# A change to a kernel

A Trainium2 kernel in raw Bass. Each change is traced through the code before it is run; then its result is given, and at the end why.

## The inputs

From the reference program:

~~~python
D_MODEL = 1024
BATCH = 1
SEQ = 256
DEPTH = 1
D_MIX = D_MODEL
N_HEADS_A = 8
HEAD_DIM_A = 64
DIL_CONFIGS = ((128, 1), (512, 4), (2048, 16))
Q_BLOCK = 128
N_HEADS_B = 8
QK_NOPE = 64
QK_ROPE = 32
V_DIM = 64
Q_LORA = 384
KV_LORA = 256
ROPE_BASE = 10000.0
D_FF = 2816
CONV_WIDTH = 3
EPS = 1e-6
NEG = -1e30
WIDTH_A = N_HEADS_A * HEAD_DIM_A
WIDTH_B = N_HEADS_B * V_DIM
IN_SIZES = (WIDTH_A, WIDTH_A, WIDTH_A, Q_LORA, KV_LORA, QK_ROPE)
D_IN = sum(IN_SIZES)
SPLIT_POINTS = tuple(int(v) for v in np.cumsum(IN_SIZES)[:-1])
DEPTH_2 = 4
N_MIXERS = 3
GRID_W = 64
CONV_WIDTH_2 = 31
NAT_HEADS = 16
NAT_HEAD_DIM = D_MODEL // NAT_HEADS
NAT_MAX_KH = 8
NAT_KW = 16
RET_HEADS = 4
RET_KEY_DIM = D_MODEL // RET_HEADS
RET_VAL_DIM = 2 * RET_KEY_DIM
RET_CHUNK = 128
RET_ROPE_BASE = 10000.0
FFN_DIM = ((8 * D_MODEL // 3 + 127) // 128) * 128
FFN_CONV_WIDTH = 3
N_CONV_LAYERS = (DEPTH_2 + 2) // 3
N_NAT_LAYERS = (DEPTH_2 + 1) // 3
N_RET_LAYERS = DEPTH_2 // 3
def setup_inputs(seed=0):
    out = dict(first_inputs(seed))
    for name, value in second_inputs(seed + 1).items():
        if name != "x":
            out[name + "_2"] = value
    return out
def setup_inputs(seed=0):
    import zlib
    import numpy as np
    out = dict(_drawn_inputs(seed))
    spreads = {}
    factors = {'norm1_g_2': 3.119,
     'norm2_g_2': 2.817,
     'conv_b_in_2': 4.588,
     'conv_ln_g_2': 4.291,
     'conv_ln_b_2': 4.737,
     'nat_q_norm_g_2': 8.0,
     'nat_k_norm_g_2': 8.0,
     'nat_rpb_2': 27.493,
     'ret_gn_g_2': 23.667,
     'ffn_dw_b_2': 2.773}
    for name, (base, spread) in spreads.items():
        noise = np.random.default_rng([zlib.crc32(name.encode()), seed]).standard_normal(out[name].shape)
        drawn = base * np.exp(spread * noise) if base else spread * noise
        out[name] = __import__('jax').numpy.asarray(drawn.astype(out[name].dtype))
    for name, factor in factors.items():
        out[name] = (out[name] * factor).astype(out[name].dtype)
    return out
~~~

## The kernel

This version passes the check below. Parts that the changes do not touch are left out, as marked.

~~~python
import math
import numpy as np
import concourse.bass as bass
from concourse import mybir
from collections import Counter
from contextlib import ExitStack
F32 = mybir.dt.float32
F32R = mybir.dt.float32r
ACT = mybir.ActivationFunctionType
ALU = mybir.AluOpType
AX = mybir.AxisListType
P = 128
S = 256
# ... lines 14 to 17 left out
FF = 2816
FT = FF // P
# ... lines 20 to 27 left out
ROWS = S // GW
# ... lines 29 to 36 left out
GROUP = 256
# ... lines 38 to 50 left out
    at, off = {}, 0
# ... lines 52 to 56 left out
        at[name] = off
        off += n
    return at, off
def pre_gain(name, t):
    if name == "mix":
        return "norm_mix_pre", t
    if name == "ffn0":
        return "norm_ffn_pre", t
    if name.startswith("ffn"):
        return "norm2_g_2", DT * (int(name[3:]) - 1) + t
    return "norm1_g_2", DT * ("conv0", "nat", "ret", "conv1").index(name) + t
def const_layout():
    at, off = {}, 0
    for name, n in (("ident", P), ("ones", P), ("half_ones", P), ("rope_cos", S), ("rope_sin", S),
                    ("rot_cos", S), ("rot_sin", S), ("fwd", 2 * S), ("bwd", 2 * S)):
        at[name] = off
# ... lines 73 to 75 left out
    at, n = const_layout()
# ... lines 77 to 101 left out
        for at, part in ((0, re), (REST, im), (32, swapped_im), (32 + REST, swapped_re)):
# ... lines 103 to 133 left out
def window_bias(rpb):
    token = np.arange(S)
    col, row = token // ROWS, token % ROWS
    start = np.clip(col - KW // 2, 0, GW - KW)
    out = np.empty((P, NH, 2, P), np.float32)
    for b, first in enumerate(WINDOWS):
        q, key = np.arange(64 * b, 64 * b + 64)[:, None], np.arange(first, first + P)[None, :]
        inside = (col[key] >= start[q]) & (col[key] < start[q] + KW)
        at = np.clip(col[key] - col[q] + KW - 1, 0, 2 * KW - 2)
# ... lines 143 to 147 left out
    to = np.arange(S)
# ... lines 149 to 153 left out
def build_program(nc, wstream, x_in, turned_in, params_in, gains_in, consts_in, bias_in, window_in, taps_in, conv_rows_in,
# ... lines 155 to 171 left out
    with ExitStack() as ctx:
        def sb(name, shape, dt=F32):
            return ctx.enter_context(nc.sbuf_tensor(name, shape, dt))
        def sem(name):
            return ctx.enter_context(nc.semaphore(name))
        raw = sb("raw", [P, RING, CH])
# ... lines 178 to 185 stand in the diff
        sq = sb("sq", [P, 2, 2 * S])
        rs_v = sb("rs_v", [P, 2 * S])
        rs_y = sb("rs_y", [P, 2 * S])
        rs_t = sb("rs_t", [P, 2 * S])
        rs_row = sb("rs_row", [P, S])
        neg_max = sb("neg_max", [P, 4])
        z_inv = sb("z_inv", [P, 2, 2, 4])
# ... lines 193 to 199 left out
        tok_y = sb("tok_y", [P, 2])
        tok_t = sb("tok_t", [P, 2])
        tok_n = sb("tok_n", [P, 2])
        y_st = sb("y_st", [P, 2, 4, 6])
        unread = sb("unread", [P, 16])
        y_mv = sb("y_mv", [P, 2, 2])
        r_mv = sb("r_mv", [P, RH, 2, 2])
# ... lines 207 to 213 stand in the diff
        raw_full = [sem(f"raw_full{i}") for i in range(RING)]
        bias_full = [sem(f"bias_full{i}") for i in range(4)]
# ... lines 216 to 222 left out
        hi_done, lo_done, chunk_used = sem("hi_done"), sem("lo_done"), sem("chunk_used")
        x_ready = sem("x_ready")
# ... lines 225 to 231 stand in the diff
        ars_done, newton = sem("ars_done"), sem("newton")
        hn_done, hhi_done, hlo_done = sem("hn_done"), sem("hhi_done"), sem("hlo_done")
# ... lines 234 to 236 left out
        prod_done, uhi_done, ulo_done = sem("prod_done"), sem("uhi_done"), sem("ulo_done")
# ... lines 238 to 249 left out
        wave_step, wave_sum, wave_hi, wave_lo = sem("wave_step"), sem("wave_sum"), sem("wave_hi"), sem("wave_lo")
# ... lines 251 to 253 left out
        half_set, sq_hi_done, sq_lo_done = sem("half_set"), sem("sq_hi_done"), sem("sq_lo_done")
# ... lines 255 to 262 left out
        def pcol(name, i=0):
            return par[:, PA[name] + i:PA[name] + i + 1]
        def pair(view, t):
            return view[:, 2 * t:2 * t + 2, :].rearrange("p a b -> p (a b)")
        def x_piece(q):
            return x[:, q // 2, (q % 2) * 512:(q % 2 + 1) * 512]
        def sum_at(q):
# ... lines 270 to 275 stand in the diff
            return xs[:, q // 2, (q % 2) * 512:(q % 2 + 1) * 512]
        def halves(view):
            return view.rearrange("p (a b) -> p a b", a=2)
        def table(c, inverse, at):
            off = at * P + (DFT if inverse and widths[c] > DFT else 0)
            return w_hi[:, c % RING, off:off + P], w_lo[:, c % RING, off:off + P]
        def section(e):
            return ((0, 512), (512, 256), (768, 256))[e]
        def part_slots(e, t):
            return (slice(8 + 2 * t, 10 + 2 * t), slice(14 + t, 15 + t), slice(t, t + 1))[e]
        def wave_slots(e, b):
            return (slice(8 + 2 * b, 10 + 2 * b), slice(2 + b, 3 + b), slice(5 + b, 6 + b))[e]
        def glu_slot(g, t):
            return (8 + 2 * t, 9 + 2 * t, 14 + t, t)[g]
        def wave_bank(e, b):
            return bank[b if e == 2 else 3 + b]
        def y_bank_conv(e, t):
            return bank[(3 if e == 1 else 6) + t]
# ... lines 294 to 297 left out
        def by_column(view):
            return view.rearrange("p (r c) -> p c r", r=ROWS)
        def columns_of(view):
            return view.rearrange("p (c r) -> p c r", r=ROWS)
        def by_row_again(view):
            return view.rearrange("p (c r) -> p r c", r=ROWS)
        def rows_of(view):
# ... lines 305 to 315 stand in the diff
        def region(off, *dims):
            n = int(np.prod(dims))
            assert off + n <= ARENA, (off, n)
            v = arena[:, off:off + n]
            if len(dims) == 2:
                v = v.rearrange("p (a b) -> p a b", a=dims[0])
            return v
# ... lines 323 to 334 left out
        x_gains, x_turned = region(A0 + 4624, DT), region(A0 + 4624 + DT, DT, S)
        qk_n = region(A0, 16, S)
        v_n = region(A0 + 4096, 2, NH * VW)
        t_n = region(A0 + 6176, NH * S)
        v_w = region(A0 + 6176 + NH * S, 2, NH * VW)
        order_n = region(A0 + 6176 + NH * S, 4, P)
        lin = region(0, 2, 512)
# ... lines 342 to 347 stand in the diff
        y_conv = region(2560, 2, D)
        y_norm = region(0, 2, D)
        B0 = 4608
        spectra = region(B0, 2, D)
        h_conv = region(B0, DT, S)
        sp_rest = region(B0 + 2048, D)
        tap_table = region(B0 + 3072, P)
# ... lines 355 to 419 left out
        def _(pool):
# ... lines 421 to 472 left out
            for name in stages:
                c0 = first_chunk[name]
                if name == "mix":
# ... lines 476 to 479 left out
                    for h in range(HA):
                        if h == 2:
                            pool.wait_ge(hlo_done, DT + 5)
# ... lines 483 to 487 left out
                    pool.wait_ge(hlo_done, 2 * DT + 5)
# ... lines 489 to 492 left out
                if name.startswith("conv") and c0 == 0:
                    conv_tables(int(name[4:]))
                if name == "nat":
                    if c0 == 0:
                        bias_table()
                    for n in range(8):
# ... lines 499 to 505 stand in the diff
                    windows(0)
                    pool.wait_ge(evac_done, k["evac"] + 12)
# ... lines 508 to 510 left out
                if name.startswith("conv"):
                    k["conv"] += 1
                    pool.wait_ge(wave_lo, 9 * k["conv"])
                    low_parts(c0 + 10, 256, first_half=True)
                if name == "ret":
                    for c in range(8):
                        dst = (k_r if c % 2 else q_r)[:, 2 * (c // 2):2 * (c // 2) + 2, :]
                        a, b = rot[:, 2 * (c % 2), :], rot[:, 2 * (c % 2) + 1, :]
                        pool.wait_ge(rot_v, k["rot_v"] + 2 * c + 2)
                        nc.gpsimd.tensor_tensor(dst[:, 0, :], a[:, 0:S], b[:, S:2 * S], ALU.subtract).then_inc(rot_p, 1)
                        nc.gpsimd.tensor_tensor(dst[:, 1, :], b[:, 0:S], a[:, S:2 * S], ALU.add).then_inc(rot_p, 1)
# ... lines 522 to 533 left out
        def _(act):
# ... lines 535 to 580 left out
            def value_evac(c, dst, scaled=True, heads=None, func=ACT.Copy, banks=None, roots=tok_y):
                for j in range(2):
# ... lines 583 to 585 left out
                    else:
                        act.wait_ge(chunk_used, c + 2)
# ... lines 588 to 605 left out
            def x_squares(pieces):
                for n in pieces:
                    q = ORDER[n]
                    if k["x"]:
                        act.wait_ge(x_ready, k["x"] - 3 + n)
# ... lines 611 to 617 stand in the diff
                    for n in range(4):
                        k["turned"] += 1
                        act.wait_ge(turned, k["turned"])
                        for t in (2 * n, 2 * n + 1):
                            src, dst = turn_bank(n)[:, (t % 2) * S:(t % 2 + 1) * S], h_hi[:, t, :]
                            if columns:
                                src, dst = by_column(src), columns_of(dst)
                            nc.scalar.activation(dst, src, ACT.Identity, scale=gain(t)).then_inc(hhi_done, 1)
                else:
                    act.wait_ge(idle_set, 1)
                    tables_of(ACT.Abs_reciprocal_sqrt)
                    for t in range(DT):
                        if t % 2 == 0:
                            act.wait_ge(turned_full[t // 2], 16)
                        nc.scalar.activation(h_hi[:, t, :], x_turned[:, t, :], ACT.Identity, scale=x_gains[:, t:t + 1]).then_inc(hhi_done, 1)
                        if t % 2:
                            n = t // 2
                            quarter = slice(n * QUARTER, (n + 1) * QUARTER)
                            act.wait_ge(quarter_full[n] if n < 3 else raw_full[0], 16)
                            nc.scalar.activation(w_hi[:, 0, quarter], raw[:, 0, quarter], ACT.Copy).then_inc(half_hi if n < 3 else hi_done, 1)
                    for c in (1, 2):
                        act.wait_ge(first_half[c - 1], 16)
                        nc.scalar.activation(w_hi[:, c, 0:HALF], raw[:, c, 0:HALF], ACT.Copy).then_inc(half_hi, 1)
                        act.wait_ge(raw_full[c], 16)
                        nc.scalar.activation(w_hi[:, c, HALF:CH], raw[:, c, HALF:CH], ACT.Copy).then_inc(hi_done, 1)
                    x_squares((0, 1))
                x_squares((2, 3))
                token_root()
                split_hi(c0 + 2 if c0 else RING)
                if then:
                    then()
                if not by_row:
# ... lines 650 to 656 stand in the diff
            def post(c):
                tables_of(ACT.Abs_reciprocal_sqrt)
                for n, q in enumerate(ORDER):
                    if n < 3:
                        act.wait_ge(sum_ready, k["whole"] + n + 1)
                    else:
                        act.wait_ge(chunk_used, c + 1)
                    nc.scalar.activation(xs_piece(q), bank[DOWN0 + q][:, :], ACT.Square, accum_out=sum_at(q)).then_inc(piece_sq, 1)
                token_root()
            def attention(turned_groups, gain, extra, dve_copies=(), last_values=None, keys=S):
                g0 = k["heads"]
                for g in range(g0, g0 + 17):
                    n = g - g0
                    if n < 16:
# ... lines 671 to 673 left out
                        for j in range(2):
                            i = 2 * (g % 2) + j
                            view = sc_buf[:, g % 3, j * keys:(j + 1) * keys]
                            src = view if has_bias(g) else bank[g % 2][:, j * keys:(j + 1) * keys]
# ... lines 678 to 692 left out
            def turned_hi(group, gain):
                k["y_turned"] += 1
                act.wait_ge(y_turned, k["y_turned"])
                src = y_bank(group, 1)
# ... lines 697 to 710 left out
            def ffn(index, c0):
                T0 = k["ffn"] * FT
                pb = PA["ffn_dw"] + index * FT * 8
                def centre(t, a):
                    act.wait_ge(up_ready, t + (T0 + 1))
                    if not isinstance(t, int) or t >= 2:
                        act.wait_ge(prod_done, t + (T0 - 1))
                    for w in range(2):
                        def tap(n):
                            return par[:, bass.ds(t * 8 + (pb + 4 * w + n), 1)]
                        nc.scalar.activation(lin[:, a, w * S:(w + 1) * S], up_n[:, a, w * S:(w + 1) * S],
                                             ACT.Identity, bias=tap(3), scale=tap(1)).then_inc(lin_done, 1)
                def gelu(t, a):
                    act.wait_ge(taps_done, t * 4 + (4 * T0 + 3))
                    nc.scalar.activation(lin[:, a, 0:S], lin[:, a, 0:S], ACT.Gelu_apprx_tanh).then_inc(gelu_done, 1)
                def loop_split(i, a):
                    c = c0 + 1 + a
# ... lines 728 to 744 stand in the diff
                c0 = first_chunk[name]
                def decay_functions():
                    nc.scalar.activation(dec[:, 0, :], par[:, PA["ret_log2_inv_decay_2"]:PA["ret_log2_inv_decay_2"] + 8],
                                         ACT.Exp, scale=-math.log(2.0)).then_inc(dec_a, 1)
                    act.wait_ge(dec_v, 1)
                    nc.scalar.activation(dec[:, 2, :], dec[:, 1, :], ACT.Ln).then_inc(dec_a, 1)
# ... lines 751 to 757 stand in the diff
                            split_hi(c0 + c + 2)
                        if c == 6:
# ... lines 760 to 777 left out
                    for c in range(9, 15):
                        split_hi(c0 + c + 2)
                        if c >= 11:
                            dst, src = (q_b, k_b)[c // 13], bank[(c0 + c) % 3]
                            act.wait_ge(chunk_used, c0 + c + 1)
# ... lines 783 to 800 left out
                    for n in range(2):
                        k["y_turned"] += 1
                        act.wait_ge(y_turned, k["y_turned"])
                        for t in range(2):
                            nc.scalar.activation(h_hi[:, 4 + 2 * n + t, :], bank[n][:, t * S:(t + 1) * S], ACT.Identity,
                                                 scale=pcol("out_norm_b", 2 * n + t)).then_inc(hhi_done, 1)
# ... lines 807 to 813 left out
                elif name.startswith("conv"):
# ... lines 815 to 817 left out
                    def tap_spectra(half):
                        cols = slice(512 * half, 512 * half + 512)
                        for b, dst in enumerate((spectra[:, 0, cols], spectra[:, 1, cols], sp_rest[:, cols])):
                            act.wait_ge(taps_turned, 6 * (k["conv"] - 1) + 3 * half + b + 1)
                            nc.scalar.activation(dst, bank[5 + b][:, :], ACT.Copy).then_inc(spectrum, 1)
# ... lines 823 to 826 left out
                    def parts(g):
                        for t in range(2):
                            act.wait_ge(glu_done, u0 + 2 * g + t + 1)
                            nc.scalar.activation(h_hi[:, glu_slot(g, t), :], glu_out[:, t, :], ACT.Copy).then_inc(part_hi, 1)
                    def wave_parts(e):
                        first, n = section(e)
# ... lines 833 to 839 stand in the diff
                            act.wait_ge(unwaved, 2 * (k["conv"] - 1) + e + 1)
                        else:
                            act.wait_ge(first_unwaved, k["conv"])
                        for t in range(1 + (e < 2)):
                            ins = nc.scalar.activation(y_conv[:, t, first:first + n], y_bank_conv(e, t)[:, 0:n], ACT.Copy)
                        ins.then_inc(y_out, 1)
                    def y_evac_last():
                        first, n = section(2)
                        act.wait_ge(y_stats, 3 * k["conv"])
                        nc.scalar.activation(y_conv[:, 1, first:first + n], y_bank_conv(2, 1)[:, 0:n], ACT.Copy).then_inc(y_last, 1)
# ... lines 850 to 880 left out
                    for t in range(8):
# ... lines 882 to 890 left out
                        nc.scalar.activation(h_hi[:, t, :], h, ACT.Copy).then_inc(hhi_done, 1)
# ... lines 892 to 897 left out
                elif name == "nat":
                    nc.scalar.activation(half_ones_r, cc("half_ones", P), ACT.Copy).then_inc(half_set, 1)
                    for c in range(12):
                        if 0 < c < 11:
                            split_hi(c0 + c + 2)
                        if c < 8:
                            evac(c0 + c, pair(qk_n, c), bank[(c0 + c) % 3][:, :])
# ... lines 905 to 911 stand in the diff
                            act.wait_ge(tok_kept, 1)
                            value_evac(c0 + 8, v_n, heads=0, banks=value_banks(name, 8), roots=tok_n)
# ... lines 914 to 919 left out
                elif name == "ret":
# ... lines 921 to 939 left out
                    def head_parts(h):
                        for n in range(2):
                            act.wait_ge(ret_turned, 2 * h + n + 1)
                            for t in range(2):
                                slot = 4 * h + 2 * n + t
# ... lines 945 to 962 left out
        def _(dve):
# ... lines 964 to 1196 left out
            def turned_lo(group, gain):
                src = y_bank(group, 1)
# ... lines 1199 to 1201 left out
                for t in range(2):
                    part, slot = src[:, t * S:(t + 1) * S], 2 * group + t
                    if gain is None:
                        ins = nc.vector.tensor_tensor(rows_of(h_lo[:, slot, :]), by_row_again(part), rows_of(h_hi[:, slot, :].bitcast(F32)), ALU.subtract)
                    else:
                        ins = nc.vector.scalar_tensor_tensor(h_lo[:, slot, :], part, gain(slot), h_hi[:, slot, :].bitcast(F32),
                                                             ALU.mult, ALU.subtract)
                    ins.then_inc(hlo_done, 1)
# ... lines 1210 to 1220 stand in the diff
                        w = n % 2
                        src, dst = up_n[:, a, w * S:(w + 1) * S], lin[:, a, w * S:(w + 1) * S]
                        if n < 2:
                            dve.wait_ge(lin_done, t * 2 + (2 * T0 + 2))
                            o, i_, tap = dst[:, 1:S], src[:, 0:S - 1], 0
                        else:
                            dve.wait_ge(taps_done, t * 4 + (4 * T0 + n - 1))
                            o, i_, tap = dst[:, 0:S - 1], src[:, 1:S], 2
                        nc.vector.scalar_tensor_tensor(o, i_, par[:, bass.ds(t * 8 + (pb + 4 * w + tap), 1)], o,
                                                       ALU.mult, ALU.add).then_inc(taps_done, 1)
                def gated_value(t, a):
                    dve.wait_ge(gelu_done, t + (T0 + 1))
                    dve.wait_ge(taps_done, t * 4 + (4 * T0 + 4))
# ... lines 1234 to 1249 stand in the diff
                    dve.wait_ge(hi_done, i * 3 + (c + 1))
# ... lines 1251 to 1282 stand in the diff
            for name in stages:
                c0 = first_chunk[name]
                def gain(t, name=name):
                    return pcol(*pre_gain(name, t))
                if name == "mix":
# ... lines 1288 to 1311 left out
                    def turned_products(i):
                        src = bank[(c0 + 9 + i) % 3]
# ... lines 1314 to 1388 left out
                elif name.startswith("conv"):
# ... lines 1390 to 1403 left out
                    def gated_parts(g):
# ... lines 1405 to 1410 left out
                        for t in range(2):
                            slot = glu_slot(g, t)
# ... lines 1413 to 1415 left out
                    def products(e):
# ... lines 1417 to 1425 left out
                        else:
                            dve.wait_ge(waved, 2 * (k["conv"] - 1) + e)
                        if e == 0:
                            dve.wait_ge(spectrum, 6 * k["conv"])
                            dve.wait_ge(newton, k["newton"])
                        else:
                            dve.wait_ge(wave_lo, 3 * (e0 + e))
# ... lines 1433 to 1436 left out
                        nc.vector.tensor_tensor(wave[:, 0, 0:n], a, b, ALU.subtract).then_inc(wave_sum, 1)
# ... lines 1438 to 1441 left out
                        nc.vector.tensor_tensor(wave[:, 1, 0:n], c, d, ALU.add).then_inc(wave_sum, 1)
# ... lines 1443 to 1451 left out
                                 .then_inc(rest_table, 1)
                    def wave_parts(e):
# ... lines 1454 to 1463 stand in the diff
                        for t in halves_:
                            for at in range(first, first + n, GROUP):
                                src = y_conv[:, t, at:at + GROUP]
                                if (e, t) == (2, 1):
                                    dve.wait_ge(chunk_used, c0 + 10)
                                    src = y_bank_conv(e, t)[:, 0:n]
# ... lines 1470 to 1472 left out
                    dve.wait_ge(conv_loaded, 112 * k["conv"])
# ... lines 1474 to 1553 left out
                elif name == "ret":
# ... lines 1555 to 1639 left out
                    def head_parts(h):
                        for n in range(2):
# ... lines 1642 to 1644 left out
                            for t in range(2):
                                slot = 4 * h + 2 * n + t
# ... lines 1647 to 1678 left out
        def _(pe):
            k = Counter()
            ones, half_ones, ident = cc("ones", P), cc("half_ones", P), cc("ident", P)
# ... lines 1682 to 1688 left out
                            last = nc.tensor.transpose(turn_bank(n)[:, at:at + P], x[:, j, t * P:(t + 1) * P], ident)
                    last.then_inc(turned, 1)
# ... lines 1691 to 1706 stand in the diff
            def h_parts(t, a=0, n=S):
                return h_hi[:, t, a:a + n], h_lo[:, t, a:a + n]
            def feature_chunk(c, h0=0, n_k=8, n_m=2, wait_h=None, free=None, between=None):
                if free:
                    pe.wait_ge(*free)
                if c >= RING:
                    pe.wait_ge(lo_done, c + 1)
                steps = [(m, t) for m in range(n_m) for t in range(n_k)]
                if wait_h is not None:
                    steps = [(m, t) for t in range(n_k) for m in range(n_m)]
                for m, t in steps:
                    if wait_h is not None and m == 0:
                        pe.wait_ge(hlo_done, wait_h + t + 1)
                    if c == 0 and m == 0 and t % 2 == 0:
                        pe.wait_ge(*((half_lo, t // 2 + 1) if t < 6 else (lo_done, 1)))
                    if c in (1, 2) and t == 0:
                        pe.wait_ge(*((lo_done, c + 1) if m else (half_lo, c + 3)))
                    last = product(up_bank(c)[:, m * S:(m + 1) * S], weights(c, (m * n_k + t if c else 2 * t + m) * P), h_parts(h0 + t),
                                   (m, t) == (0, 0), t == n_k - 1, skip_group_check=True)
                    if between and (m, t) == (1, 2):
                        between()
                last.then_inc(chunk_used, 1)
            def token_chunk(c, second, h0=0, n_k=4, free=None, wait_h=None, banks=None):
                pe.wait_ge(lo_done, c + 1)
                for j in range(2):
                    if not second and free and free[j]:
                        pe.wait_ge(*free[j])
                    dst = banks[j][:, :] if banks else bank[(c - second + j) % 3][:, :]
# ... lines 1735 to 1745 left out
            def sums(sources, matrix=None, width=S, start=True, stop=True):
# ... lines 1747 to 1804 left out
            def attention(scores, values, turned_groups):
# ... lines 1806 to 1824 left out
                def value(g):
# ... lines 1826 to 1829 left out
                    if h == 0 and g - g0 >= 8:
                        pe.wait_ge(hlo_done, k["hlo"] + (g - g0) // 2 - 2)
# ... lines 1832 to 1848 left out
            def turn_outputs(group, dst, ready):
                pe.wait_ge(*ready)
                for t in range(2):
                    for j in range(2):
                        at = (2 * group + t) * P
                        last = nc.tensor.transpose(dst[:, t * S + j * P:t * S + (j + 1) * P], y_tok[:, j, at:at + P], ident)
# ... lines 1855 to 1881 stand in the diff
                k["ffn"] += 1
            pe.wait_ge(idle_set, 1)
            for _ in range(14):
                last = nc.tensor.matmul(bank[7][:, 0:P], hn[:, 0, 0:P], hn[:, 0, 0:P], start=True, stop=True)
            last.then_inc(idle_used, 1)
            for name in stages:
# ... lines 1888 to 1895 left out
                if name == "mix":
                    for c in range(9):
# ... lines 1898 to 1900 left out
                        else:
                            feature_chunk(c0 + c, wait_h=k["hlo"] if c == 0 else None, free=free,
                                          between=root_row if c == 2 else None)
# ... lines 1904 to 1946 left out
                elif name.startswith("conv"):
                    k["conv"] += 1
                    u0, e0 = 8 * (k["conv"] - 1), 3 * (k["conv"] - 1)
                    def tap_spectra(half):
                        if half:
                            pe.wait_ge(spectrum, 6 * (k["conv"] - 1) + 3)
# ... lines 1953 to 1956 left out
                    def transform(e, c):
                        _, n = section(e)
                        pe.wait_ge(lo_done, c + 1)
                        if e == 1:
# ... lines 1961 to 1970 stand in the diff
                        pe.wait_ge(lo_done, c + 1)
                        pe.wait_ge(wave_lo, 3 * (e0 + e) + 3)
                        if e == 2:
                            pe.wait_ge(y_out, e0 + 1)
# ... lines 1975 to 1984 stand in the diff
                    def w_in(n, c):
                        g = n // 2
                        free = [(biased_v, u0 + 2 * g - 2) if g >= 2 else None, (biased_v, u0 + 2 * g - 1) if g else None]
                        token_chunk(c0 + c, n % 2, free=free, wait_h=k["hlo"] if g == 0 else None,
                                    banks=(glu_bank(g, 0), glu_bank(g, 1)))
                    pe.wait_ge(conv_loaded, 112 * k["conv"])
# ... lines 1991 to 2009 left out
                    pe.wait_ge(spectrum, 6 * k["conv"])
                    for n in range(4):
                        pe.wait_ge(y_normal, 8 * (k["conv"] - 1) + 2 * n + 2)
# ... lines 2013 to 2018 left out
                    k["hlo"] += 8
                elif name == "nat":
                    def split_sum(n):
                        hi, lo = sq_parts(k["sq"])
                        k["sq"] += 1
                        if k["stat"]:
# ... lines 2025 to 2032 stand in the diff
                        pe.wait_ge(order_loaded, 16)
                        for j in range(2):
# ... lines 2035 to 2087 left out
                    for c in range(12):
                        free = (evac_done, e0 + c - 2) if c >= 3 else None
                        if c < 8:
                            feature_chunk(c0 + c, wait_h=k["hlo"] if c == 0 else None, free=free,
                                          between={1: root_columns, 2: lambda: split_sum(0)}.get(c))
# ... lines 2093 to 2178 left out
    at = 0
    def put(*blocks):
        nonlocal at
        flat = np.concatenate([b.reshape(P, -1) for b in blocks], 1)
# ... lines 2183 to 2192 left out
        flat = split_columns(w, cols)
# ... lines 2194 to 2261 left out
    at, n = param_layout()
# ... lines 2263 to 2276 left out
    both = np.concatenate([taps, bias], 1).transpose(0, 3, 2, 1, 4)
# ... lines 2278 to 2311 left out
~~~

## The check

Each version is built for the chip and then run in the instruction-level simulator with its race detector on. The run must end, and the outputs must be finite and agree with the reference within bounds. A version can fail by a data race, a semaphore race, a deadlock, NaN or inf, wrong values, a read of memory that it has not written, or a refusal by the build. The simulator fills memory that was never written with NaN and refuses most reads of bytes that still belong to an earlier tile.

## Change 1, to the kernel above

~~~diff
--- before.py
+++ after.py
@@ -178,8 +178,8 @@
         w_hi = sb("w_hi", [P, RING, CH], F32R)
         w_lo = sb("w_lo", [P, RING, CH], F32R)
         x = sb("x", [P, 2, D])
-        h_hi = sb("h_hi", [P, 16, S], F32R)
-        h_lo = sb("h_lo", [P, 16, S], F32R)
+        h_both = sb("h_both", [P, 16, 2, S], F32R)
+        h_hi, h_lo = h_both[:, :, 0, :], h_both[:, :, 1, :]
         par = sb("par", [P, NP_])
         cst = sb("cst", [P, NC_])
         hn = sb("hn", [P, 2, S])
@@ -207,7 +207,8 @@
         r_v, r_y, r_t, r_b = (sb(n, [P, RH, 2]) for n in ("r_v", "r_y", "r_t", "r_b"))
         ARENA = 16960
         arena = sb("arena", [P, ARENA])
-        bank = [ctx.enter_context(nc.psum_tensor(f"bank{i}", [P, 512], F32)) for i in range(8)]
+        psum = ctx.enter_context(nc.psum_tensor("bank", [P, 8, 512], F32))
+        bank = [psum[:, (i + 1) % 8, :] for i in range(8)]
         stat = bank[7]
         DOWN0 = 3
         ORDER = (0, 2, 1, 3)
@@ -225,7 +226,7 @@
         gain_loaded = sem("gain_loaded")
         piece_sq, v_ready, turned = sem("piece_sq"), sem("v_ready"), sem("turned")
         root_diag, row_sum, row_done = sem("root_diag"), sem("row_sum"), sem("row_done")
-        up_ready = sem("up_ready")
+        up_low, up_sum, up_ready = sem("up_low"), sem("up_sum"), sem("up_ready")
         wide_half = sem("wide_half")
         evac_v = sem("evac_v")
         sq_done, sum_done, stat_read = sem("sq_done"), sem("sum_done"), sem("stat_read")
@@ -270,6 +271,10 @@
             return ss[:, 2 * (q % 2) + q // 2:2 * (q % 2) + q // 2 + 1]
         def up_bank(c):
             return bank[3] if c == RING else bank[c % 3]
+        def up_banks(a):
+            return psum[:, 2 * a:2 * a + 2, :]
+        def row_bank(name):
+            return bank[DOWN0] if name.startswith("ffn") else stat
         def turn_bank(n):
             return bank[DOWN0 + ORDER[n]]
         def xs_piece(q):
@@ -305,11 +310,13 @@
             return view.rearrange("p (r c) -> p r c", r=ROWS)
         def window_values(h, b):
             return (v_n[:, 0, :], v_w[:, 0, :], v_w[:, 1, :], v_n[:, 1, :])[b][:, h * VW:(h + 1) * VW]
+        def by_slot(view):
+            return view.rearrange("p (a b) -> p a b", b=S)
         def flat(view):
             return view.rearrange("p a b -> p (a b)")
         def sq_parts(g):
             at = slice(8 + 2 * (g % 2), 10 + 2 * (g % 2))
-            return flat(h_hi[:, at, :]), flat(h_lo[:, at, :])
+            return h_hi[:, at, :], h_lo[:, at, :]
         half_ones_r = h_hi[:, 12, 0:P]
         def turn_bank_conv(n):
             return bank[(0, 1, 2, 7)[n]]
@@ -342,6 +349,7 @@
         up_n = region(1536, 2, 512)
         u32 = region(1024, 2, S)
         xs = region(2560, 2, D)
+        up_l = region(2560, 2, 512)
         glu_in = region(0, 2, 512)
         glu_out = region(1024, 2, GROUP)
         wave = region(1536, 2, 512)
@@ -499,7 +507,7 @@
                         g = k["sq"]
                         hi, lo = sq_parts(g)
                         pool.wait_ge(sq_hi_done, n + 1)
-                        nc.gpsimd.tensor_tensor(lo, sq[:, g % 2, :], hi.bitcast(F32), ALU.subtract).then_inc(sq_lo_done, 1)
+                        nc.gpsimd.tensor_tensor(lo, halves(sq[:, g % 2, :]), hi.bitcast(F32), ALU.subtract).then_inc(sq_lo_done, 1)
                         k["sq"] += 1
                     pool.wait_ge(ones_set, 6)
                     pool.wait_ge(evac_done, k["evac"] + 10)
@@ -611,7 +619,7 @@
                     else:
                         act.wait_ge(x_loaded, 16)
                     nc.scalar.activation(xs_piece(q), x_piece(q), ACT.Square, accum_out=sum_at(q)).then_inc(piece_sq, 1)
-            def prenorm(c0, gain, by_row=True, then=None, columns=False):
+            def prenorm(c0, gain, by_row=True, then=None, columns=False, row=stat):
                 if c0:
                     split_hi(c0 + 1, second=True)
                     x_squares((0, 1))
@@ -650,7 +658,7 @@
                     return
                 k["row"] += 1
                 act.wait_ge(row_sum, k["row"])
-                src, dst = stat[:, 0:S], rs_row[:, :]
+                src, dst = row[:, 0:S], rs_row[:, :]
                 if columns:
                     src, dst = by_column(src), columns_of(dst)
                 nc.scalar.activation(dst, src, ACT.Copy).then_inc(row_done, 1)
@@ -728,17 +736,37 @@
                     act.wait_ge(raw_full[c % RING], i * 16 + 16 * (c // RING + 1))
                     act.wait_ge(chunk_used, i * 3 + (c - RING + 1))
                     nc.scalar.activation(w_hi[:, c % RING, :], raw[:, c % RING, :], ACT.Copy).then_inc(hi_done, 1)
+                def low_sums(t, a, used):
+                    act.wait_ge(chunk_used, used)
+                    if not isinstance(t, int) or t >= 2:
+                        act.wait_ge(up_sum, t + (T0 - 1))
+                    nc.scalar.activation(halves(up_l[:, a, :]), up_banks(a)[:, :, S:2 * S], ACT.Copy).then_inc(up_low, 1)
+                def high_part(t, slot, used=None):
+                    act.wait_ge(prod_done, t + (T0 + 1))
+                    if used is not None:
+                        act.wait_ge(chunk_used, used)
+                    nc.scalar.activation(h_hi[:, slot, :], u32[:, slot % 2, :], ACT.Copy).then_inc(uhi_done, 1)
+                low_sums(0, 0, c0 + 1)
                 centre(0, 0)
+                low_sums(1, 1, c0 + 2)
                 split_hi(c0 + 3)
                 centre(1, 1)
                 gelu(0, 0)
                 gelu(1, 1)
                 with act.Fori(1, FT // 2) as i:
+                    high_part(i * 2 + (-2), 8, i * 3 + (c0 - 1))
                     loop_split(i, 0)
-                    for a in range(2):
-                        centre(i * 2 + a, a)
-                        loop_split(i, 1 + a)
-                        gelu(i * 2 + a, a)
+                    high_part(i * 2 + (-1), 9, i * 3 + (c0 - 1))
+                    low_sums(i * 2, 0, i * 3 + c0)
+                    centre(i * 2, 0)
+                    loop_split(i, 1)
+                    low_sums(i * 2 + 1, 1, i * 3 + (c0 + 1))
+                    gelu(i * 2, 0)
+                    centre(i * 2 + 1, 1)
+                    loop_split(i, 2)
+                    gelu(i * 2 + 1, 1)
+                high_part(FT - 2, 10)
+                high_part(FT - 1, 11)
                 split_hi(c0 + 34)
                 k["ffn"] += 1
             for name in stages:
@@ -751,7 +779,7 @@
                 then = decay_functions if name == "ret" else None
                 if name.startswith(("ffn", "conv")):
                     then = lambda: tables_of(ACT.Silu)
-                prenorm(c0, lambda t: pcol(*pre_gain(name, t)), not name.startswith("conv"), then, name == "nat")
+                prenorm(c0, lambda t: pcol(*pre_gain(name, t)), not name.startswith("conv"), then, name == "nat", row_bank(name))
                 if name == "mix":
                     for c in range(9):
                         if c not in (0, 1, 4, 5):
@@ -833,7 +861,7 @@
                         for b in range(3):
                             act.wait_ge(wave_sum, 3 * (e0 + e) + b + 1)
                             src = wave[:, b, 0:n] if b < 2 else wave_rest[0:64, first:first + n]
-                            nc.scalar.activation(flat(h_hi[0:src.shape[0], wave_slots(e, b), :]), src, ACT.Copy).then_inc(wave_hi, 1)
+                            nc.scalar.activation(h_hi[0:src.shape[0], wave_slots(e, b), :], by_slot(src), ACT.Copy).then_inc(wave_hi, 1)
                     def y_evac_conv(e):
                         first, n = section(e)
                         if e < 2:
@@ -905,7 +933,7 @@
                             squares([(pair(qk_n, c), 512, evac_done, k["evac"])])
                             g = k["sq"] - 1
                             act.wait_ge(sq_done, g + 1)
-                            nc.scalar.activation(sq_parts(g)[0], sq[:, g % 2, :], ACT.Copy).then_inc(sq_hi_done, 1)
+                            nc.scalar.activation(sq_parts(g)[0], halves(sq[:, g % 2, :]), ACT.Copy).then_inc(sq_hi_done, 1)
                         if 1 <= c <= 8:
                             inv_sqrt(512)
                         if c == 9:
@@ -1210,11 +1238,14 @@
             def ffn(index, c0, gain):
                 T0 = k["ffn"] * FT
                 pb = PA["ffn_dw"] + index * FT * 8
-                def up_norm(t, a, bank_, used):
-                    dve.wait_ge(chunk_used, used)
+                def up_norm(t, a):
+                    dve.wait_ge(up_low, t + (T0 + 1))
                     if not isinstance(t, int) or t >= 2:
                         dve.wait_ge(taps_done, t * 4 + (4 * T0 - 4))
-                    nc.vector.tensor_tensor(halves(up_n[:, a, :]), halves(bank[bank_][:, :]),
+                    nc.vector.tensor_tensor(halves(up_n[:, a, :]), up_banks(a)[:, :, 0:S], halves(up_l[:, a, :]), ALU.add)\
+                             .then_inc(up_sum, 1)
+                    dve.wait_ge(up_sum, t + (T0 + 1))
+                    nc.vector.tensor_tensor(halves(up_n[:, a, :]), halves(up_n[:, a, :]),
                                             rs_row[:, :].unsqueeze(1).broadcast_to([P, 2, S]), ALU.mult).then_inc(up_ready, 1)
                 def taps(t, a):
                     for n in range(4):
@@ -1234,16 +1265,9 @@
                     if not isinstance(t, int) or t >= 2:
                         dve.wait_ge(ulo_done, t + (T0 - 1))
                     nc.vector.tensor_tensor(u32[:, a, :], lin[:, a, 0:S], lin[:, a, S:2 * S], ALU.mult).then_inc(prod_done, 1)
-                def parts(t, a, d_used=None):
-                    dve.wait_ge(prod_done, t + (T0 + 1))
-                    slot = 8 + a
-                    if d_used is None:
-                        slot = 10 + a
-                    else:
-                        dve.wait_ge(chunk_used, d_used)
-                    nc.vector.tensor_copy(h_hi[:, slot, :], u32[:, a, :]).then_inc(uhi_done, 1)
+                def low_part(t, slot):
                     dve.wait_ge(uhi_done, t + (T0 + 1))
-                    nc.vector.tensor_tensor(h_lo[:, slot, :], u32[:, a, :], h_hi[:, slot, :].bitcast(F32), ALU.subtract)\
+                    nc.vector.tensor_tensor(h_lo[:, slot, :], u32[:, slot % 2, :], h_hi[:, slot, :].bitcast(F32), ALU.subtract)\
                              .then_inc(ulo_done, 1)
                 def loop_split(i, a):
                     c = c0 + 1 + a
@@ -1251,32 +1275,31 @@
                     nc.vector.tensor_tensor(w_lo[:, c % RING, :], raw[:, c % RING, :], w_hi[:, c % RING, :].bitcast(F32),
                                             ALU.subtract).then_inc(lo_done, 1)
                 prenorm(gain, c0)
-                up_norm(0, 0, c0 % 3, c0 + 1)
-                up_norm(1, 1, (c0 + 1) % 3, c0 + 2)
+                up_norm(0, 0)
+                up_norm(1, 1)
                 taps(0, 0)
                 split_lo(c0 + 3)
                 taps(1, 1)
                 gated_value(0, 0)
                 def two_tiles(i):
-                    used = i * 3 + (c0 - 1)
-                    parts(i * 2 + (-2), 0, used)
                     if not isinstance(i, int):
                         loop_split(i, -1)
+                    gated_value(i * 2 + (-1), 1)
+                    low_part(i * 2 + (-2), 8)
+                    low_part(i * 2 + (-1), 9)
+                    up_norm(i * 2, 0)
                     loop_split(i, 0)
-                    up_norm(i * 2, 0, (c0 + 2) % 3, i * 3 + c0)
-                    gated_value(i * 2 + (-1), 1)
-                    parts(i * 2 + (-1), 1, used)
                     taps(i * 2, 0)
-                    up_norm(i * 2 + 1, 1, (c0 + 3) % 3, i * 3 + (c0 + 1))
+                    up_norm(i * 2 + 1, 1)
                     loop_split(i, 1)
                     gated_value(i * 2, 0)
                     taps(i * 2 + 1, 1)
                 two_tiles(1)
                 with dve.Fori(2, FT // 2) as i:
                     two_tiles(i)
-                parts(FT - 2, 0)
                 gated_value(FT - 1, 1)
-                parts(FT - 1, 1)
+                low_part(FT - 2, 10)
+                low_part(FT - 1, 11)
                 split_lo(c0 + 33)
                 split_lo(c0 + 34)
                 k["ffn"] += 1
@@ -1454,10 +1477,10 @@
                         first, n = section(e)
                         for b in range(3):
                             src = wave[:, b, 0:n] if b < 2 else wave_rest[0:32, first:first + n]
-                            hi = flat(h_hi[0:src.shape[0], wave_slots(e, b), :]).bitcast(F32)
-                            lo = flat(h_lo[:, wave_slots(e, b), :] if b < 2 else h_hi[64:96, wave_slots(e, b), :])
+                            hi = h_hi[0:src.shape[0], wave_slots(e, b), :].bitcast(F32)
+                            lo = h_lo[:, wave_slots(e, b), :] if b < 2 else h_hi[64:96, wave_slots(e, b), :]
                             dve.wait_ge(wave_hi, 3 * (e0 + e) + b + 1)
-                            nc.vector.tensor_tensor(lo, src, hi, ALU.subtract).then_inc(wave_lo, 1)
+                            nc.vector.tensor_tensor(lo, by_slot(src), hi, ALU.subtract).then_inc(wave_lo, 1)
                     def stats(e, halves_=(0, 1)):
                         first, n = section(e)
                         dve.wait_ge(y_out, e0 + e + 1)
@@ -1691,16 +1714,19 @@
             def keep_busy(n, unused):
                 for _ in range(n):
                     nc.tensor.transpose(unused[:, 0:P], ident, ident)
-            def root_row():
+            def root_row(dst=stat):
                 k["row"] += 1
                 pe.wait_ge(root_diag, 2 * k["row"])
                 if k["stat"]:
                     pe.wait_ge(stat_read, k["stat"])
-                nc.tensor.matmul(stat[:, 0:S], ones, hn[:, 0, :], start=True, stop=True).then_inc(row_sum, 1)
+                nc.tensor.matmul(dst[:, 0:S], ones, hn[:, 0, :], start=True, stop=True).then_inc(row_sum, 1)
             def product(dst, w_parts, x_parts, start, stop, **kw):
                 nc.tensor.matmul(dst, w_parts[0], x_parts[0], start=start, stop=False, **kw)
                 nc.tensor.matmul(dst, w_parts[1], x_parts[0], start=False, stop=False, **kw)
                 return nc.tensor.matmul(dst, w_parts[0], x_parts[1], start=False, stop=stop, **kw)
+            def section_product(dst, w_parts, slots, start, stop):
+                x_parts = h_hi[:, slots, :], h_lo[:, slots, :]
+                return product(by_slot(dst), w_parts, x_parts, start, stop, skip_group_check=True)
             def weights(c, at, n=P):
                 s = c % RING
                 return w_hi[:, s, at:at + n], w_lo[:, s, at:at + n]
@@ -1855,27 +1881,32 @@
                 last.then_inc(y_turned, 1)
             def ffn(c0):
                 T0 = k["ffn"] * FT
-                def up(t, c, slot_c, between=None):
+                def up(t, a, c, slot_c, wait_h=None, between=None):
                     pe.wait_ge(lo_done, c + 1)
-                    if not isinstance(t, int) or t >= 3:
-                        pe.wait_ge(up_ready, t + (T0 - 1))
-                    for m in range(2):
-                        for kt in range(8):
-                            last = product(bank[slot_c % 3][:, m * S:(m + 1) * S], weights(slot_c, (8 * m + kt) * P),
-                                           h_parts(kt), kt == 0, kt == 7)
-                            if between and (m, kt) == (1, 2):
-                                between()
+                    if not isinstance(t, int) or t >= 2:
+                        pe.wait_ge(up_sum, t + (T0 - 1))
+                    steps = [(m, kt) for m in range(2) for kt in range(8)]
+                    if wait_h is not None:
+                        steps = [(m, kt) for kt in range(8) for m in range(2)]
+                    for m, kt in steps:
+                        if wait_h is not None and m == 0:
+                            pe.wait_ge(hlo_done, wait_h + kt + 1)
+                        w, dst = weights(slot_c, (8 * m + kt) * P), up_banks(a)[:, m, :]
+                        nc.tensor.matmul(halves(dst), w[0], h_both[:, kt, :, :], start=kt == 0, stop=kt == 7, skip_group_check=True)
+                        last = nc.tensor.matmul(dst[:, 0:S], w[1], h_hi[:, kt, :], start=False, stop=kt == 7, skip_group_check=True)
+                        if between and (m, kt) == (1, 2):
+                            between()
                     last.then_inc(chunk_used, 1)
                 def down(i, c, slot_c, first=False, last_=False):
                     down_chunk(c, slot_c, 10 if last_ else 8, first, last_, [(ulo_done, i * 2 + (T0 + 1 + a)) for a in range(2)])
-                feature_chunk(c0, wait_h=k["hlo"])
-                up(1, c0 + 1, c0 + 1, root_row)
-                up(2, c0 + 2, c0 + 2)
-                up(3, c0 + 3, c0 + 3)
+                up(0, 0, c0, c0, wait_h=k["hlo"])
+                up(1, 1, c0 + 1, c0 + 1, between=lambda: root_row(bank[DOWN0]))
+                up(2, 0, c0 + 2, c0 + 2)
+                up(3, 1, c0 + 3, c0 + 3)
                 down(0, c0 + 4, c0 + 4, first=True)
                 with pe.Fori(2, FT // 2) as i:
                     for a in range(2):
-                        up(i * 2 + a, i * 3 + (c0 - 1 + a), c0 + 2 + a)
+                        up(i * 2 + a, a, i * 3 + (c0 - 1 + a), c0 + 2 + a)
                     down(i - 1, i * 3 + (c0 + 1), c0 + 4)
                 down(FT // 2 - 1, c0 + 32, c0 + 32, last_=True)
                 k["hlo"] += 8
@@ -1961,10 +1992,8 @@
                             pe.wait_ge(wave_sum, 3 * e0 + 3)
                         for t in range(2):
                             pe.wait_ge(part_lo, u0 + 2 * (1, 2, 3)[e] + t + 1)
-                            x_parts = flat(h_hi[:, part_slots(e, t), :]), flat(h_lo[:, part_slots(e, t), :])
                             for b in range(3):
-                                last = product(wave_bank(e, b)[:, 0:n], table(c, False, 3 * t + b), x_parts, t == 0, t == 1,
-                                               skip_group_check=True)
+                                last = section_product(wave_bank(e, b)[:, 0:n], table(c, False, 3 * t + b), part_slots(e, t), t == 0, t == 1)
                         last.then_inc(waved if e else chunk_used, 1)
                     def inverse(e, c):
                         _, n = section(e)
@@ -1975,10 +2004,9 @@
                         pe.wait_ge(rest_table, k["conv"])
                         for t in range(2):
                             for b in range(2):
-                                v_parts = flat(h_hi[:, wave_slots(e, b), :]), flat(h_lo[:, wave_slots(e, b), :])
-                                product(y_bank_conv(e, t)[:, 0:n], table(c, True, 2 * b + t), v_parts, b == 0, False)
-                            last = nc.tensor.matmul(y_bank_conv(e, t)[:, 0:n], table(c, True, 4 + t)[0][0:96, :],
-                                                    flat(h_hi[0:96, wave_slots(e, 2), :]), start=False, stop=True)
+                                section_product(y_bank_conv(e, t)[:, 0:n], table(c, True, 2 * b + t), wave_slots(e, b), b == 0, False)
+                            last = nc.tensor.matmul(by_slot(y_bank_conv(e, t)[:, 0:n]), table(c, True, 4 + t)[0][0:96, :],
+                                                    h_hi[0:96, wave_slots(e, 2), :], start=False, stop=True, skip_group_check=True)
                             if (e, t) == (2, 0):
                                 last.then_inc(first_unwaved, 1)
                         last.then_inc(unwaved if e < 2 else chunk_used, 1)
@@ -2025,8 +2053,8 @@
                             pe.wait_ge(stat_read, k["stat"])
                         pe.wait_ge(half_set, 1)
                         pe.wait_ge(sq_lo_done, n + 1)
-                        nc.tensor.matmul(stat[:, 0:2 * S], half_ones_r, hi, start=True, stop=False)
-                        nc.tensor.matmul(stat[:, 0:2 * S], half_ones_r, lo, start=False, stop=True).then_inc(sum_done, 1)
+                        nc.tensor.matmul(halves(stat[:, 0:2 * S]), half_ones_r, hi, start=True, stop=False)
+                        nc.tensor.matmul(halves(stat[:, 0:2 * S]), half_ones_r, lo, start=False, stop=True).then_inc(sum_done, 1)
                         k["stat"] += 1
                     def root_columns():
                         root_row()
~~~

### Trace

1. The diff, in order.
   - `h_hi`, `h_lo` become strided views of `h_both [P,16,2,S]`, with the same total bytes.
   - Eight `bank` tensors become views of one `psum [P,8,512]`: `bank[i]` is physical bank (i+1)%8.
   - New semaphores `up_low`, `up_sum`.
   - `up_banks(a)` is psum 2a and 2a+1. `row_bank` is `bank[3]` for ffn, otherwise `stat`.
   - `by_slot`; `sq_parts` becomes 3-D; new scratch `up_l` at arena 2560..3583.
   - Pool: the subtract in nat becomes 3-D.
   - ACT: `prenorm` takes `row`; ffn gains `low_sums` and `high_part` with a new order; conv and nat writes become 3-D.
   - DVE: `up_norm` becomes an add then a multiply; `parts` shrinks to `low_part`; new order; conv `wave_parts` becomes 3-D.
   - PE: `root_row(dst)`, `section_product`, a new `up`, and 3-D operands in conv and nat.

2. Physical banks. `up_banks(0)` is psum 0,1 = `bank[7]`, `bank[0]`; `up_banks(1)` is psum 2,3 = `bank[1]`, `bank[2]`. The down banks 3..6 are psum 4..7. The up and down sets are disjoint. `stat` is `bank[7]`, so the row sum must move, and for ffn both sides move it: PE calls `root_row(bank[DOWN0])` and ACT reads `row_bank(name)`. The tensor takes 8*512*4 = 16384 bytes per partition, exactly PSUM.

3. Does the row sum in `bank[3]` overwrite turned x? `turn_bank(0)` is `bank[3]`. `up(0, …, wait_h=k["hlo"])` waits for `hlo_done` of all eight parts, and each low part follows its high part, so both readers have finished before `up(1)` issues `root_row`. Does `down(0)` overwrite the row before ACT copies it? ACT copies it in `prenorm`, before its own `low_sums(0)`. `down(0)` waits for `ulo_done`, which descends from `up_low`, so the copy precedes it.

4. The arithmetic of `up`. The first matmul has stationary `w[0]`, moving `h_both[:, kt, :, :]` of 2*256 = 512 columns, and output `halves(dst)`, one whole bank. It leaves w_hi·h_hi in columns 0..255 and w_hi·h_lo in 256..511. The second adds w_lo·h_hi to columns 0..255. `start=kt == 0` clears the bits of one bank only; the Trainium skill's PSUM page gives the zero region as that bank in the written quadrants. The first matmul sets all 512 columns' bits, so later ones add. With `wait_h`, m alternates between two different banks, so neither clear harms the other. The add in `up_norm` forms the same three products as `product`. The bound of 512 output columns is met exactly.

5. Who writes `up_l`, and is it free? `low_sums` writes it from `up_banks(a)[:, :, S:2 * S]`, a [P,2,256] read with dim 0 as the partition. DVE reads it after `up_low >= t+T0+1`. It shares bytes with `xs`. Squares into `xs` in `prenorm` precede ACT's wait on `row_sum`; the row is built from those squares' sums, though the root's lines are left out. For t>=2 `low_sums` waits `up_sum >= t+T0-1`, the add of t-2, so the slot is free. `up_l` ends at 3584, below B0 = 4608; `lin` ends at 1024, `u32` at 1536 and `up_n` at 2560. Post-ffn squares reach `xs` after the down chunks, which descend from the last add.

6. PSUM ordering for the up banks. PE `up(t)`, t>=2, waits `up_sum >= t+T0-1`, so the add of t-2 has read columns 0..255. That add waited on `up_low` of t-2, so ACT has finished too. ACT and DVE never read one bank together: the add of t follows the low read of t. While t is read, PE writes the other pair until the add finishes. No collision follows. DVE's add has one PSUM input and the multiply none, as the PSUM page requires.

7. First trips, with T0=0 and FT=22. ACT runs low0, centre0, low1, split c0+3, centre1, gelu0, gelu1. DVE runs norm0, norm1, taps0, split c0+3, taps1, gated0. norm1 needs low1, after centre0, which needs only norm0. DVE's split needs `hi_done` before centre1; taps1 needs centre1. gelu1 waits `taps_done` 7. No cycle.
   Trip i=1: ACT `high_part(0)` needs `prod_done` 1 and `chunk_used` c0+2; both hold. `high_part(1)` needs `prod_done` 2: DVE's `gated_value(1)` heads `two_tiles(1)`. Low parts 0 and 1 follow. `low_sums(2)` needs `chunk_used` 3+c0, chunk c0+2; that `up(2)` needs `up_sum` 1. `up_norm(2)` waits `up_low` 3 and `taps_done` 4. `low_sums(3)` needs c0+4, then gelu(2) needs `taps_done` 11; DVE does taps(2) before norm(3). centre(3) precedes DVE's taps(3), and gelu(3) waits for 15. It runs through.

8. Middle trip i=2. `high_part(2, 8)` waits `chunk_used` c0+5, which is `down(0)` on chunk c0+4, the last reader of slots 8 and 9. `down(0)` needs `ulo_done` 2 and the weights of c0+4, both already issued. DVE `loop_split(2,-1)` is chunk c0+6, whose hi came from ACT's `loop_split(1,2)`. `gated_value(3)` waits `ulo_done` 2, then `high_part(3)` sees `prod_done` 4. `up(5)` uses c0+6, and `down(1)` uses c0+7, from ACT `loop_split(2,0)` and then DVE `loop_split(2,0)`. Each wait refers to earlier work.

9. Last trip i=10 and tail. PE's up chunks are c0+29 and c0+30; `low_sums(20)` waits c0+30 and `low_sums(21)` c0+31, both correct. In the tail DVE does `gated_value(21)` with `ulo_done` 20; ACT fills slots 10 and 11; `low_part` reads u32 slots 0 and 1 by `slot % 2`. The last down waits `ulo_done` 21 and 22 with base 10. ACT's last in-loop split is c0+33, matching DVE's `split_lo(c0+33)`.

10. WAR in the gated path. `u32` is overwritten by gated(t) only after `ulo_done` of t-2, which follows ACT's high copy. `h_lo` is written after `uhi_done`, which followed the chunk wait. `up_n` is rewritten after the taps of t-2, themselves after `lin_done`. The in-place multiply has a wait on `up_sum` after the add, so the same-engine read is ordered.

11. Does the split of `h_both` break flattened views? The printed `flat` uses on h slots in nat and conv are all replaced. `by_slot` gives 2x256 for n=512 and 1x256 for n=256, matching `part_slots` and `wave_slots` lengths 2, 1, 1. Partition ranges 0:64, 0:96 and 64:96 are kept. `sq` halves match the two slots. The `sq` slots 8..11 and `half_ones_r` in 12 keep their relative places. Uses in left-out lines cannot be judged.

12. Is `bank[7]` free when `up(0)` overwrites it without a `stat_read` wait? Earlier sums, conv turns and conv outputs in it feed values that end in x, and `up(0)` waits for parts of the new x through `hlo_done`. After ffn, the next stage's row sum in `stat` follows the last down, which descends from the last read of psum 0.

13. Finding: no printed line fails. The riskiest new access is `up(t)` overwriting a bank pair read by two engines; `pe.wait_ge(up_sum, t + (T0 - 1))`, with the add's own wait on `up_low`, closes it. The remaining doubt is in left-out h-view uses and the builder's handling of the 8-bank tensor. The forecast is a pass.

Verdict before the run: it passes the check (chance of passing: 82 in 100).

### Result

The version passed the check. It also gave the right result on a Trainium2 chip.

## Why change 1 passed

A near version was refused by the build:

~~~text
AssertionError: tensor_tensor: in0 and in1 cannot both be in PSUM; an instruction reads at most one non-scalar input from PSUM (copy one to SBUF first)
  line 979, in build_program: @block.vector
  line 1396, in _: ffn(n, c0, gain)
  line 1267, in ffn: up_norm(0, 0, c0 + 1)
  line 1235, in up_norm: nc.vector.tensor_tensor(halves(up_n[:, a, :]), sums[:, :, 0:S], sums[:, :, S:2 * S], ALU.add).then_inc(up_sum, 1)
~~~

From that version to this one (the hunks that bear on the fault; 5 others are left out):

~~~diff
--- before.py
+++ after.py
@@ -227,5 +227,5 @@
         piece_sq, v_ready, turned = sem("piece_sq"), sem("v_ready"), sem("turned")
         root_diag, row_sum, row_done = sem("root_diag"), sem("row_sum"), sem("row_done")
-        up_sum, up_ready = sem("up_sum"), sem("up_ready")
+        up_low, up_sum, up_ready = sem("up_low"), sem("up_sum"), sem("up_ready")
         wide_half = sem("wide_half")
         evac_v = sem("evac_v")
@@ -350,4 +350,5 @@
         u32 = region(1024, 2, S)
         xs = region(2560, 2, D)
+        up_l = region(2560, 2, 512)
         glu_in = region(0, 2, 512)
         glu_out = region(1024, 2, GROUP)
@@ -736,4 +737,9 @@
                     act.wait_ge(chunk_used, i * 3 + (c - RING + 1))
                     nc.scalar.activation(w_hi[:, c % RING, :], raw[:, c % RING, :], ACT.Copy).then_inc(hi_done, 1)
+                def low_sums(t, a, used):
+                    act.wait_ge(chunk_used, used)
+                    if not isinstance(t, int) or t >= 2:
+                        act.wait_ge(up_sum, t + (T0 - 1))
+                    nc.scalar.activation(halves(up_l[:, a, :]), up_banks(a)[:, :, S:2 * S], ACT.Copy).then_inc(up_low, 1)
                 def high_part(t, slot, used=None):
                     act.wait_ge(prod_done, t + (T0 + 1))
@@ -741,5 +747,7 @@
                         act.wait_ge(chunk_used, used)
                     nc.scalar.activation(h_hi[:, slot, :], u32[:, slot % 2, :], ACT.Copy).then_inc(uhi_done, 1)
+                low_sums(0, 0, c0 + 1)
                 centre(0, 0)
+                low_sums(1, 1, c0 + 2)
                 split_hi(c0 + 3)
                 centre(1, 1)
@@ -749,10 +757,13 @@
                     high_part(i * 2 + (-2), 8, i * 3 + (c0 - 1))
                     loop_split(i, 0)
-                    for a in range(2):
-                        centre(i * 2 + a, a)
-                        if a == 0:
-                            high_part(i * 2 + (-1), 9, i * 3 + (c0 - 1))
-                        loop_split(i, 1 + a)
-                        gelu(i * 2 + a, a)
+                    high_part(i * 2 + (-1), 9, i * 3 + (c0 - 1))
+                    low_sums(i * 2, 0, i * 3 + c0)
+                    centre(i * 2, 0)
+                    loop_split(i, 1)
+                    low_sums(i * 2 + 1, 1, i * 3 + (c0 + 1))
+                    gelu(i * 2, 0)
+                    centre(i * 2 + 1, 1)
+                    loop_split(i, 2)
+                    gelu(i * 2 + 1, 1)
                 high_part(FT - 2, 10)
                 high_part(FT - 1, 11)
@@ -1228,10 +1239,10 @@
                 T0 = k["ffn"] * FT
                 pb = PA["ffn_dw"] + index * FT * 8
-                def up_norm(t, a, used):
-                    dve.wait_ge(chunk_used, used)
+                def up_norm(t, a):
+                    dve.wait_ge(up_low, t + (T0 + 1))
                     if not isinstance(t, int) or t >= 2:
                         dve.wait_ge(taps_done, t * 4 + (4 * T0 - 4))
-                    sums = up_banks(a)
-                    nc.vector.tensor_tensor(halves(up_n[:, a, :]), sums[:, :, 0:S], sums[:, :, S:2 * S], ALU.add).then_inc(up_sum, 1)
+                    nc.vector.tensor_tensor(halves(up_n[:, a, :]), up_banks(a)[:, :, 0:S], halves(up_l[:, a, :]), ALU.add)\
+                             .then_inc(up_sum, 1)
                     dve.wait_ge(up_sum, t + (T0 + 1))
                     nc.vector.tensor_tensor(halves(up_n[:, a, :]), halves(up_n[:, a, :]),
~~~

The place where it could most easily have broken is the sum in `up_norm`. The new `up` leaves w_hi·h_hi plus w_lo·h_hi in columns `0:S` and w_hi·h_lo in `S:2 * S` of the same PSUM banks, and VectorE must add the two.

The near version did so with `sums[:, :, 0:S], sums[:, :, S:2 * S]`, both in PSUM. The build refused it at the first call, `up_norm(0, 0, c0 + 1)`. The message states the rule: an instruction reads at most one non-scalar input from PSUM. The PSUM page gives the same limit and says the chip would read the second input as zeros without an error.

Here ScalarE first copies the upper columns out in `low_sums`, into `up_l` in SBUF. The add then takes `up_banks(a)[:, :, 0:S], halves(up_l[:, a, :])`, one input from each memory.

The extra hop is ordered. `dve.wait_ge(up_low, t + (T0 + 1))` holds the add until the copy is done. `up_sum` guards the reuse, both in `low_sums` and in PE's `pe.wait_ge(up_sum, t + (T0 - 1))`, so neither `up_l` nor a bank pair is overwritten early.

The trace in hindsight. The forecast was right. Step 6 decided it: "DVE's add has one PSUM input and the multiply none"; steps 5 and 6 closed the waits around the hop.

Step 10 is false in "`uhi_done`, which followed the chunk wait": `high_part(FT - 2, 10)` and `high_part(FT - 1, 11)` pass no `used`, so slots 10 and 11 have no chunk wait. The ffn loop fills only slots 8 and 9, so no earlier tile of the same ffn is read from 10 or 11.

The recounted semaphore values, banks and arena bounds in steps 2 to 9 agree with the code. Steps 3, 5, 11 and 12 leaned partly on left-out lines. The result settles step 13's doubts about unseen h-view uses and the 8-bank tensor.

To carry over. When a change makes a matmul leave partial sums in separate PSUM columns, count the PSUM tensor inputs of the VectorE instruction that joins them; if one is first copied to SBUF, check the waits on the copy and on its reuse.
